# A change to a kernel

A Trainium2 kernel in raw Bass. Each change is traced through the code before it is run; then its result is given, and at the end why.

## The inputs

From the reference program:

~~~python
D_MODEL = 1024
BATCH = 1
SEQ = 512
DEPTH = 2
D_MIX = D_MODEL
A_WIDTH = D_MIX // 2
B_WIDTH = D_MIX - A_WIDTH
A_HEADS = 4
A_HEAD_DIM = A_WIDTH // A_HEADS
CHUNK = 128
B_HEADS = 4
B_VAL_DIM = B_WIDTH // B_HEADS
B_KEY_DIM = B_VAL_DIM // 2
QK_WIDTH = B_HEADS * B_KEY_DIM
GATE_RANK = 16
GATE_NORMALIZER = 16.0
N_IN = 2 * A_WIDTH + 2 * QK_WIDTH + 2 * B_WIDTH + 2 * GATE_RANK
D_FF = 2816
CONV_WIDTH = 3
EPS = 1e-6
kernel_name = "hybrid_gmlp_gla_convffn_encoder"
_drawn_inputs = setup_inputs
def setup_inputs(seed: int = 0) -> dict:
    key = jax.random.key(seed)
    ks = jax.random.split(key, 20)
    f32 = jnp.float32
    nrm = lambda k, shape, scale: jax.random.normal(k, shape, f32) * scale
    return {
        "x": nrm(ks[0], (BATCH, SEQ, D_MODEL), 1.0),
        "g_mix": 1.0 + nrm(ks[1], (DEPTH, D_MODEL), 0.02),
        "w_in": nrm(ks[2], (DEPTH, D_MODEL, N_IN), D_MODEL ** -0.5),
        "w_s": nrm(ks[3], (DEPTH, A_HEADS, CHUNK, CHUNK), CHUNK ** -0.5),
        "b_s": 1.0 + nrm(ks[4], (DEPTH, A_HEADS, CHUNK), 0.1),
        "ln_g": 1.0 + nrm(ks[5], (DEPTH, A_HEADS, A_HEAD_DIM), 0.02),
        "ln_b": nrm(ks[6], (DEPTH, A_HEADS, A_HEAD_DIM), 0.02),
        "w_gate_f": nrm(ks[7], (DEPTH, GATE_RANK, QK_WIDTH), GATE_RANK ** -0.5),
        "b_gate_f": nrm(ks[8], (DEPTH, QK_WIDTH), 0.1),
        "w_gate_b": nrm(ks[9], (DEPTH, GATE_RANK, QK_WIDTH), GATE_RANK ** -0.5),
        "b_gate_b": nrm(ks[10], (DEPTH, QK_WIDTH), 0.1),
        "g_gla": 1.0 + nrm(ks[11], (DEPTH, B_HEADS, B_VAL_DIM), 0.02),
        "w_out": nrm(ks[12], (DEPTH, D_MIX, D_MODEL), D_MIX ** -0.5),
        "g_ffn": 1.0 + nrm(ks[13], (DEPTH, D_MODEL), 0.02),
        "w_up": nrm(ks[14], (DEPTH, D_MODEL, 2 * D_FF), D_MODEL ** -0.5),
        "conv_w": nrm(ks[15], (DEPTH, CONV_WIDTH, 2 * D_FF), CONV_WIDTH ** -0.5),
        "conv_b": nrm(ks[16], (DEPTH, 2 * D_FF), 0.02),
        "w_down": nrm(ks[17], (DEPTH, D_FF, D_MODEL), D_FF ** -0.5),
        "g_final": 1.0 + nrm(ks[18], (D_MODEL,), 0.02),
    }
def setup_inputs(seed=0):
    import zlib
    import numpy as np
    out = dict(_drawn_inputs(seed))
    spreads = {}
    factors = {'ln_g': 4.7,
     'ln_b': 4.745,
     'b_gate_f': 3.6,
     'b_gate_b': 3.343,
     'g_gla': 5.315,
     'g_ffn': 2.988,
     'conv_b': 3.093,
     'g_final': 2.906}
    for name, (base, spread) in spreads.items():
        noise = np.random.default_rng([zlib.crc32(name.encode()), seed]).standard_normal(out[name].shape)
        drawn = base * np.exp(spread * noise) if base else spread * noise
        out[name] = __import__('jax').numpy.asarray(drawn.astype(out[name].dtype))
    for name, factor in factors.items():
        out[name] = (out[name] * factor).astype(out[name].dtype)
    return out
~~~

## The kernel

This version passes the check below. Parts that the changes do not touch are left out, as marked.

~~~python
from contextlib import ExitStack
import concourse.bass as bass
from concourse import mybir
F32 = mybir.dt.float32
F32R = mybir.dt.float32r
U32 = mybir.dt.uint32
ALU = mybir.AluOpType
AXIS = mybir.AxisListType
ACT = mybir.ActivationFunctionType
P = 128
D, S, DEPTH = 1024, 512, 2
KT = D // P
CH = S // P
HEADS, DK = 4, 64
RANK = 16
DFF = 2816
FT = DFF // P
FULL_PARTS = 2
LAST_TILES = FT - FULL_PARTS * KT
EPS = 1e-6
RING = 4
SLAB = KT * P
N_K, N_Q, N_VB, N_VA, N_U, N_G, N_OUT = 0, 2, 4, 8, 12, 16, 20
N_FFN = N_OUT + KT
PART = 3 * KT
N_LAST = N_FFN + FULL_PARTS * PART
NS = N_LAST + 2 * LAST_TILES + KT
assert NS % RING == 0 and N_FFN % RING == 0 and N_LAST % RING == 0 and LAST_TILES % 2 == 0
HALVES = (slice(0, S // 2), slice(S // 2, S))
TAIL = (KT - 2, KT - 1)
SIDE = (["rankT", "spread", "sum"]
        + [f"keys{c}" for c in range(4)] + [f"state{s}" for s in range(3)]
        + [f"mix{h}" for h in range(4)] + [f"turned{h}" for h in range(4)]
        + ["ffn_spread"])
NSIDE = len(SIDE)
PAIRED = {f"score_{d}{h}": (2 * h + "fb".index(d) + 2) % RING for h in range(4) for d in "fb"}
# ... lines 37 to 40 left out
X_GROUPS = ((0,), (1,), (2,), (3,), (4, 5), (6, 7))
W_PARTS = (slice(0, 2 * P), slice(2 * P, 4 * P), slice(4 * P, SLAB))
def encoder(nc, xT, slabs, rank_w, gate_w, gate_b, spatial_w, spatial_b, ln_gb, gains, gla_gain, conv, consts, outT):
    with ExitStack() as ctx:
        def sb(name, shape, dt=F32):
            return ctx.enter_context(nc.sbuf_tensor(name, shape, dt))
        def sem(name):
            return ctx.enter_context(nc.semaphore(name))
# ... lines 49 to 51 left out
        feat_hi = sb("feat_hi", [P, 4 * S], F32R)
        feat_lo = sb("feat_lo", [P, 4 * S], F32R)
        with nc.sbuf_tensor("u", [P, 4 * S], F32) as u:
            pass
        feat2_hi = sb("feat2_hi", [P, 4 * S], F32R)
        with nc.sbuf_tensor("va", [P, 4 * S], F32) as va:
            pass
        feat2_lo = sb("feat2_lo", [P, 4 * S], F32R)
        w_raw = sb("w_raw", [P, RING * SLAB])
        w_hi = sb("w_hi", [P, RING * SLAB], F32R)
        w_lo = sb("w_lo", [P, RING * SLAB], F32R)
        arena = sb("arena", [P, 23 * S])
        rstdT = sb("rstdT", [P, S])
        ssq = sb("ssq", [P, S])
        rankT = sb("rankT", [P, S])
        rank_raw = sb("rank_raw", [P, (DEPTH + 1) * KT * 2 * RANK])
        RW = KT * 2 * RANK
        rank_split = sb("rank_split", [P, KT * P], F32R)
# ... lines 70 to 76 left out
        conv_sb = sb("conv_sb", [P, DEPTH * FT * 8])
# ... lines 78 to 92 left out
        ident, after = (consts_sb[:, i * P:(i + 1) * P] for i in range(2))
        def slot(i, n=1):
            return arena[:, i * S:(i + n) * S]
        kT, qT = [slot(0), slot(1)], [slot(2), slot(3)]
        A = [slot(h) for h in range(4)]
# ... lines 98 to 104 left out
        g = ki
        sq = [slot(12 + i) for i in range(8)]
        vb = [slot(16 + t) for t in range(4)]
        mt = vb
        state = arena[:, 20 * S:23 * S].rearrange("p (s d r e) -> p s d r e", s=3, d=2, r=2)
        z = [slot(i) for i in range(4)]
        acc = [ctx.enter_context(nc.psum_tensor(f"acc{i}", [P, S], F32)) for i in range(RING)]
        side_banks = [ctx.enter_context(nc.psum_tensor(f"side{i}", [P, S], F32)) for i in range(RING)]
        y = [bank[:, :] for bank in side_banks]
        silu_of = [y[0], y[2]]
        gated = [y[1], y[3]]
        ssq_part = side_banks[2][:, :]
        side_at = {name: i for i, name in enumerate(SIDE)}
        def side(name):
            return side_banks[PAIRED[name] if name in PAIRED else side_at[name] % RING]
        def half_bank(half, m):
            return acc[(m + 2 * half) % RING]
        last_sum = [acc[3], acc[2]]
        last_spread = [side_banks[1][:, HALVES[0]], side_banks[0][:, HALVES[1]]]
        def featT(hi, k):
            if k < 4:
                return (feat_hi if hi else feat_lo)[:, k * S:(k + 1) * S]
            return (feat2_hi if hi else feat2_lo)[:, (k - 4) * S:(k - 3) * S]
        def rank_part(lo):
            return rank_split[:, :].rearrange("p (k copy two r) -> p k copy two r", k=KT, copy=2, two=2)[:, :, :, lo, :]
# ... lines 130 to 140 left out
        raw_loaded = [sem(f"raw_loaded{i}") for i in range(RING)]
        hi_done, lo_done = sem("hi_done"), sem("lo_done")
        group_used = sem("group_used")
        acc_ready = sem("acc_ready")
# ... lines 145 to 176 left out
        feat_hi_done, feat_ready = sem("feat_hi_done"), sem("feat_ready")
        x_done = sem("x_done")
        y_ready, centre_done, taps_done = sem("y_ready"), sem("centre_done"), sem("taps_done")
        silu_done, gated_done = sem("silu_done"), sem("gated_done")
        final_done, out_stored = sem("final_done"), sem("out_stored")
        half_ready, x_half_done = sem("half_ready"), sem("x_half_done")
        sq_half_done, ssq_half_done = sem("sq_half_done"), sem("ssq_half_done")
        waits_passed = sem("waits_passed")
        NF = KT + FT
        NX = 4 * KT
        NY = 2 * FT
        def on_its_own(eng):
            eng.sem_inc(waits_passed, 1)
        def load_x(eng, g):
            first, n = X_GROUPS[g][0], len(X_GROUPS[g])
            rows = xT[first * P:(first + n) * P, :].rearrange("(k p) s -> p k s", p=P)
            eng.dma_start(x[:, first * S:(first + n) * S].rearrange("p (k s) -> p k s", k=n),
                          rows).then_inc(x_loaded[g], 16)
        block = ctx.enter_context(nc.Block())
        @block.sync
        def _(sp):
            def load_slab(L, q, j):
                sp.wait_ge(lo_done, L * NS + q * RING + (j + 1))
                sp.dma_start(w_raw[:, j * SLAB:(j + 1) * SLAB],
                             slabs[bass.ds(L * NS + q * RING + j, 1), :, :].rearrange("o p n -> (o p) n")
                             ).then_inc(raw_loaded[j], 16)
            def load_part(j, part):
                w = W_PARTS[part]
# ... lines 205 to 248 left out
        def _(pool):
            pool.memset(ones, 1.0).then_inc(ones_set, 1)
            pool.memset(eps[:, :], EPS).then_inc(lo_done, RING)
            for j, part in ((0, 0), (1, 0), (0, 1), (1, 1), (0, 2), (1, 2)):
                w = slice(j * SLAB + W_PARTS[part].start, j * SLAB + W_PARTS[part].stop)
                if part < 2:
                    pool.wait_ge(hi_part[j], part + 1)
                else:
                    pool.wait_ge(hi_done, j + 1)
                pool.tensor_tensor(w_lo[:, w], w_raw[:, w], w_hi[:, w].bitcast(F32),
                                   ALU.subtract).then_inc(lo_part[j] if part < 2 else lo_done, 1)
            pool.wait_ge(xg_ready, KT)
            for j in (2, 3):
                w = slice(j * SLAB, (j + 1) * SLAB)
                pool.wait_ge(hi_done, j + 1)
                pool.tensor_tensor(w_lo[:, w], w_raw[:, w], w_hi[:, w].bitcast(F32),
                                   ALU.subtract).then_inc(lo_done, 1)
            with pool.Fori(1, DEPTH * NS // RING) as q:
                for j in range(RING):
                    w = slice(j * SLAB, (j + 1) * SLAB)
                    pool.wait_ge(hi_done, q * RING + (j + 1))
                    pool.tensor_tensor(w_lo[:, w], w_raw[:, w], w_hi[:, w].bitcast(F32),
                                       ALU.subtract).then_inc(lo_done, 1)
        @block.scalar
        def _(act):
            def split_hi(j):
                w = slice(j * SLAB, (j + 1) * SLAB)
                act.activation(w_hi[:, w], w_raw[:, w], ACT.Copy).then_inc(hi_done, 1)
            def split_after(L, n):
                act.wait_ge(raw_loaded[n % RING], 16 * (L * (NS // RING)) + 16 * (n // RING + 2))
                split_hi(n % RING)
            def gain_hi(m, r):
                act.activation(xg_hi[:, bass.ds(m * S, S)], x[:, bass.ds(m * S, S)], ACT.Copy,
                               scale=gains_sb[:, bass.ds(r * KT + m, 1)]).then_inc(xg_hi_done, 1)
            def square(m, r, buffer):
                act.activation(sq[buffer], x[:, bass.ds(m * S, S)], ACT.Square).then_inc(sq_done, 1)
            def emit(m, j, r, x_count, final_norm_after):
                act.wait_ge(*x_count)
                on_its_own(act)
                if not final_norm_after:
                    gain_hi(m, r)
                act.wait_ge(ssq_added, r * KT + m - 1)
                on_its_own(act)
                square(m, r, j % 2)
                if final_norm_after:
                    with act.If(r < 2 * DEPTH):
                        gain_hi(m, r)
# ... lines 296 to 344 left out
            with act.Fori(0, DEPTH) as L:
# ... lines 346 to 482 left out
                def up_quad(slab, tile, feat):
                    for b in range(2):
                        f = L * FT + tile + b
                        for v in range(2):
                            j = 2 * b + v
                            coef = (f * 2 + v) * 4
                            act.wait_ge(y_ready, f * 2 + v + 1)
                            on_its_own(act)
                            act.activation(z[j], y[j], ACT.Identity,
                                           scale=conv_sb[:, bass.ds(coef + 1, 1)],
                                           bias=conv_sb[:, bass.ds(coef + 3, 1)]).then_inc(centre_done, 1)
                            act.wait_ge(raw_loaded[j], 16 * (L * (NS // RING)) + 4 * slab + 32)
                            split_hi(j)
                            if v == 0:
                                act.wait_ge(taps_done, f * 4 + 2)
                                act.activation(silu_of[b], z[j], ACT.Silu).then_inc(silu_done, 1)
                        act.wait_ge(gated_done, f + 1)
                        on_its_own(act)
                        act.activation(feat(b), gated[b], ACT.Copy).then_inc(feat_hi_done, 1)
                def down(slab):
                    with act.Fori(0, KT // RING) as q:
                        for j in range(RING):
                            act.wait_ge(acc_ready, L * NS + slab + q * RING + (j + 1))
                            act.wait_ge(raw_loaded[j], 16 * (L * (NS // RING)) + 4 * slab + 16 * q + 32)
                            split_hi(j)
                def last_down(slab, m, next_first):
                    j = m % RING
                    act.wait_ge(acc_ready, L * NS + slab + (m + 1))
                    with act.If(L * NS + (slab + m + RING) < DEPTH * NS):
                        act.wait_ge(raw_loaded[j], 16 * (L * (NS // RING)) + 4 * slab + 16 * (m // RING) + 32)
                        split_hi(j)
                    emit(m, j, L * 2 + 2, (x_done, L * NX + (m + NX - KT + 1 + RING)), not next_first)
                with act.Fori(0, FULL_PARTS) as part:
                    for half, dst in ((0, feat_hi), (1, feat2_hi)):
                        with act.Fori(0, 2) as q:
                            up_quad(part * PART + q * RING + (N_FFN + half * 8), part * KT + q * 2 + half * 4,
                                    lambda b: dst[:, bass.ds(q * (2 * S) + b * S, S)])
                    down(part * PART + (N_FFN + 2 * KT))
                for q in range(LAST_TILES // 2):
                    up_quad(N_LAST + q * RING, FULL_PARTS * KT + 2 * q, lambda b: featT(True, 2 * q + b))
                act.activation(ln_std[:, 0:1], ones[:, 0:1], ACT.Sqrt)
                for m in range(KT):
                    if m in TAIL:
                        with act.If(L < DEPTH - 1):
# ... lines 527 to 548 left out
        def _(dve):
# ... lines 550 to 589 left out
            with dve.Fori(0, DEPTH) as L:
# ... lines 591 to 755 left out
                def add_to_x(n, m, j):
                    dve.wait_ge(acc_ready, n + 1)
                    dve.tensor_tensor(x[:, bass.ds(m * S, S)], x[:, bass.ds(m * S, S)], acc[j][:, :],
                                      ALU.add).then_inc(x_done, 1)
# ... lines 760 to 766 left out
                def up_quad(slab, tile, feat, feat_lo_of):
                    def low_part(b):
                        dve.wait_ge(feat_hi_done, L * NF + tile + (b + KT + 1))
                        dve.tensor_tensor(feat_lo_of(b), gated[b], feat(b).bitcast(F32),
                                          ALU.subtract).then_inc(feat_ready, 1)
                    for b in range(2):
                        f = L * FT + tile + b
                        for v in range(2):
                            j = 2 * b + v
                            coef = (f * 2 + v) * 4
                            dve.wait_ge(acc_ready, L * NS + slab + (j + 1))
                            dve.tensor_tensor(y[j], acc[j][:, :], rstdT[:, :],
                                              ALU.mult).then_inc(y_ready, 1)
                            if b == 1 and v == 0:
                                low_part(0)
                            dve.wait_ge(centre_done, f * 2 + v + 1)
                            dve.wait_ge(y_ready, f * 2 + v + 1)
                            for tap, to, of in ((0, z[j][:, 1:S], y[j][:, 0:S - 1]),
                                                (2, z[j][:, 0:S - 1], y[j][:, 1:S])):
                                dve.scalar_tensor_tensor(out=to, in0=of,
                                                         scalar=conv_sb[:, bass.ds(coef + tap, 1)], in1=to,
                                                         op0=ALU.mult, op1=ALU.add).then_inc(taps_done, 1)
                                dve.wait_ge(taps_done, f * 4 + (2 * v + tap // 2 + 1))
                        dve.wait_ge(silu_done, f + 1)
                        dve.tensor_tensor(gated[b], silu_of[b], z[2 * b + 1], ALU.mult).then_inc(gated_done, 1)
                    low_part(1)
                with dve.Fori(0, FULL_PARTS) as part:
                    for half, hi, lo in ((0, feat_hi, feat_lo), (1, feat2_hi, feat2_lo)):
                        with dve.Fori(0, 2) as q:
                            up_quad(part * PART + q * RING + (N_FFN + half * 8), part * KT + q * 2 + half * 4,
                                    lambda b: hi[:, bass.ds(q * (2 * S) + b * S, S)],
                                    lambda b: lo[:, bass.ds(q * (2 * S) + b * S, S)])
                    with dve.Fori(0, KT // RING) as q:
                        for j in range(RING):
                            add_to_x(L * NS + part * PART + q * RING + (N_FFN + 2 * KT + j), q * RING + j, j)
                for q in range(LAST_TILES // 2):
                    up_quad(N_LAST + q * RING, FULL_PARTS * KT + 2 * q, lambda b: featT(True, 2 * q + b),
                            lambda b: featT(False, 2 * q + b))
                def last_down(m):
                    add_to_x(L * NS + (m + N_LAST + 2 * LAST_TILES), m, m % RING)
                    if m in TAIL:
                        gain_lo(m, L * 2 + 2)
                    add_square(m, L * 2 + 2, m % 2)
                    if m not in TAIL:
                        with dve.If(L < DEPTH - 1):
                            gain_lo(m, L * 2 + 2)
# ... lines 813 to 862 left out
        def _(pe):
# ... lines 864 to 873 left out
            def feat(k):
                return featT(True, k), featT(False, k)
            def project(j, source, blocks=KT, ready=None):
                for k in range(blocks):
                    if ready is not None:
                        pe.wait_ge(ready[0], ready[1] + (k + 1))
                    last = three(acc[j][:, :], w_block(j, k * P), source(k), k == 0, k == blocks - 1)
                last.then_inc(acc_ready, 1)
            def project_pair(source, blocks, ready):
                early = blocks - 2
                for k, j in ([(k, j) for j in range(2) for k in range(early)]
                             + [(k, j) for k in range(early, blocks) for j in range(2)]):
                    if j == 0:
                        pe.wait_ge(ready[0], ready[1] + (k + 1))
                    last = three(acc[j][:, :], w_block(j, k * P), source(k), k == 0, k == blocks - 1)
                    if k == blocks - 1:
                        last.then_inc(acc_ready, 1)
# ... lines 891 to 904 left out
            for L in range(DEPTH):
# ... lines 906 to 958 left out
                def token_major(n0, s, bank_free=None):
                    slab_wait(n0 + s)
                    for kk in range(2):
                        k = 2 * s + kk
                        for t in range(CH):
                            if k == 0:
                                pe.wait_ge(*bank_free(t))
                            (wh, wl), (ah, al) = w_block(s, kk * S, S), xg(k, t * P, P)
                            pe.matmul(acc[t][:, :], ah, wh, start=(k == 0), stop=False)
                            pe.matmul(acc[t][:, :], al, wh, start=False, stop=False)
                            last = pe.matmul(acc[t][:, :], ah, wl, start=False, stop=(k == KT - 1))
                            if k == KT - 1:
                                last.then_inc(acc_ready, 1)
                    if s < 3:
                        last.then_inc(group_used, 1)
# ... lines 974 to 1095 left out
                def up_first(slab, x_before, with_scale):
                    for j in range(RING):
# ... lines 1098 to 1100 left out
                        if with_scale and j == 0:
                            pe.wait_ge(o_gated, L * 4 + 2)
                            pe.wait_ge(ssq_added, (L * 2 + 2) * KT)
                            spread("ffn_spread", ssq[:, :])
                def up_rest(slab, y_before, quads):
                    with pe.Fori(1, quads) as q:
                        for j in range(RING):
                            pe.wait_ge(lo_done, L * NS + q * RING + (slab + j + 1 + RING))
                            pe.wait_ge(y_ready, L * NY + q * RING + (y_before + j + 1 - RING))
                            project(j, xg)
                def down_tile(j, q, slab, x_before, y_before, blocks, feats):
                    pe.wait_ge(lo_done, L * NS + q * RING + (slab + j + 1 + RING))
                    pe.wait_ge(y_ready, L * NY + (y_before + j + 1))
                    pe.wait_ge(x_done, L * NX + q * (j + 1) + (x_before + RING))
                    if j == 1:
                        project_pair(feat, blocks, (feat_ready, L * NF + feats))
                    else:
                        project(j, feat, blocks)
                for part in range(FULL_PARTS + 1):
                    tiles = KT if part < FULL_PARTS else LAST_TILES
                    slab = N_FFN + part * PART
                    up_first(slab, part * KT, part == 0)
                    up_rest(slab, part * 2 * KT, tiles // 2)
                    places = (slab + 2 * tiles, (part + 1) * KT, part * 2 * KT + 2 * tiles - RING, tiles,
                              (part + 1) * KT)
                    if part < FULL_PARTS:
                        with pe.Fori(0, KT // RING) as q:
                            for j in (1, 2, 3):
                                down_tile(j, q, *places)
                    else:
                        for j in (1, 2, 3):
                            down_tile(j, 0, *places)
                        down_tile(1, 1, *places)
                        if L < DEPTH - 1:
                            for j in (2, 3):
                                down_tile(j, 1, *places)
            def half_tile(half, m, blocks):
                j, w = m % RING, HALVES[half]
                n = (DEPTH - 1) * NS + N_LAST + 2 * LAST_TILES + m
                if half == 0:
                    pe.wait_ge(lo_done, n + 1 + RING)
                pe.wait_ge(x_done, (DEPTH - 1) * NX + 3 * KT + m + 2 * half - RING + 1 + RING)
                for k in blocks:
                    last = three(half_bank(half, m)[:, w], w_block(j, k * P), (feat(k)[0][:, w], feat(k)[1][:, w]),
# ... lines 1145 to 1169 left out
def kernel(x, g_mix, w_in, w_s, b_s, ln_g, ln_b, w_gate_f, b_gate_f, w_gate_b, b_gate_b,
# ... lines 1171 to 1177 left out
     g_gla, w_out, g_ffn, w_up, conv_w, conv_b, w_down, g_final) = ins
    f32 = np.float32
    def channel_major(w, rows, col):
        t = len(rows) // P
        out = np.zeros((P, SLAB), f32)
        out[:, :t * P] = w[rows.start:rows.stop, col:col + P].reshape(t, P, P).transpose(1, 0, 2).reshape(P, t * P)
        return out
    def token_major(w, s, col):
        return w[2 * s * P:2 * (s + 1) * P, col:col + S].reshape(2, P, S).transpose(1, 0, 2).reshape(P, SLAB)
    A_W = B_W = 512
    QK = HEADS * DK
    U, VA, Q, K, VB, G = 0, A_W, 2 * A_W, 2 * A_W + QK, 2 * A_W + 2 * QK, 2 * A_W + 2 * QK + B_W
    R = G + B_W
    every = range(0, D)
    slabs = []
    for l in range(DEPTH):
# ... lines 1194 to 1198 left out
        slabs += [channel_major(w_out[l], every, m * P) for m in range(KT)]
        for first in range(0, FT, KT):
            tiles = range(first, min(first + KT, FT))
            for f in tiles:
                slabs += [channel_major(w_up[l], every, f * P), channel_major(w_up[l], every, DFF + f * P)]
            rows = range(tiles.start * P, tiles.stop * P)
            slabs += [channel_major(w_down[l], rows, m * P) for m in range(KT)]
    slabs = np.stack(slabs)
    gate = np.zeros((DEPTH, P, 2 * QK), f32)
    for rows in range(0, P, 2 * RANK):
        gate[:, rows:rows + RANK, :QK] = w_gate_f
        gate[:, rows + RANK:rows + 2 * RANK, QK:] = w_gate_b
    gate_bias = np.concatenate([b_gate_f, b_gate_b], 1).reshape(DEPTH * 4, P).T
# ... lines 1212 to 1230 left out
    args = [nc.dram_tensor(n, a.shape, F32, kind="ExternalInput").ap() for n, a in arrays.items()]
    args.append(nc.dram_tensor("outT", (D, S), F32, kind="ExternalOutput").ap())
# ... lines 1233 to 1236 left out
~~~

## The check

Each version is built for the chip and then run in the instruction-level simulator with its race detector on. The run must end, and the outputs must be finite and agree with the reference within bounds. A version can fail by a data race, a semaphore race, a deadlock, NaN or inf, wrong values, a read of memory that it has not written, or a refusal by the build. The simulator fills memory that was never written with NaN and refuses most reads of bytes that still belong to an earlier tile.

## Change 1, to the kernel above

~~~diff
--- before.py
+++ after.py
@@ -27,6 +27,9 @@
 NS = N_LAST + 2 * LAST_TILES + KT
 assert NS % RING == 0 and N_FFN % RING == 0 and N_LAST % RING == 0 and LAST_TILES % 2 == 0
 HALVES = (slice(0, S // 2), slice(S // 2, S))
+H = S // 2
+KP = KT // 2
+QUADS = KT // RING
 TAIL = (KT - 2, KT - 1)
 SIDE = (["rankT", "spread", "sum"]
         + [f"keys{c}" for c in range(4)] + [f"state{s}" for s in range(3)]
@@ -60,7 +63,13 @@
         w_raw = sb("w_raw", [P, RING * SLAB])
         w_hi = sb("w_hi", [P, RING * SLAB], F32R)
         w_lo = sb("w_lo", [P, RING * SLAB], F32R)
-        arena = sb("arena", [P, 23 * S])
+        with nc.sbuf_tensor("arena", [P, 23 * S], F32) as arena:
+            pass
+        sb("arena_first", [P, 8 * S])
+        t_hi = sb("t_hi", [P, KP * 3 * H], F32R)
+        t_lo = sb("t_lo", [P, KP * 3 * H], F32R)
+        sb("arena_last", [P, 3 * S])
+        sum_s2 = sb("sum_s2", [P, SLAB])
         rstdT = sb("rstdT", [P, S])
         ssq = sb("ssq", [P, S])
         rankT = sb("rankT", [P, S])
@@ -108,6 +117,8 @@
         mt = vb
         state = arena[:, 20 * S:23 * S].rearrange("p (s d r e) -> p s d r e", s=3, d=2, r=2)
         z = [slot(i) for i in range(4)]
+        sum_s1, sum_s4 = slot(4, 2), slot(6, 2)
+        t_raw, even_copy = slot(20, 2), slot(22)[:, 0:H]
         acc = [ctx.enter_context(nc.psum_tensor(f"acc{i}", [P, S], F32)) for i in range(RING)]
         side_banks = [ctx.enter_context(nc.psum_tensor(f"side{i}", [P, S], F32)) for i in range(RING)]
         y = [bank[:, :] for bank in side_banks]
@@ -181,12 +192,20 @@
         final_done, out_stored = sem("final_done"), sem("out_stored")
         half_ready, x_half_done = sem("half_ready"), sem("x_half_done")
         sq_half_done, ssq_half_done = sem("sq_half_done"), sem("ssq_half_done")
+        hi_sum, lo_sum, sum_done = sem("hi_sum"), sem("lo_sum"), sem("sum_done")
+        unit_done, unit_added = sem("unit_done"), sem("unit_added")
+        even_copied, t2_done, t_done = sem("even_copied"), sem("t2_done"), sem("t_done")
+        t_hi_done, t_ready = sem("t_hi_done"), sem("t_ready")
         waits_passed = sem("waits_passed")
         NF = KT + FT
         NX = 4 * KT
         NY = 2 * FT
         def on_its_own(eng):
             eng.sem_inc(waits_passed, 1)
+        def raw(j):
+            return w_raw[:, j * SLAB:(j + 1) * SLAB]
+        def quad_at(L, part, g):
+            return L * (FULL_PARTS * QUADS) + part * QUADS + g, part * PART + (N_FFN + 2 * KT + g * RING)
         def load_x(eng, g):
             first, n = X_GROUPS[g][0], len(X_GROUPS[g])
             rows = xT[first * P:(first + n) * P, :].rearrange("(k p) s -> p k s", p=P)
@@ -263,12 +282,39 @@
                 pool.wait_ge(hi_done, j + 1)
                 pool.tensor_tensor(w_lo[:, w], w_raw[:, w], w_hi[:, w].bitcast(F32),
                                    ALU.subtract).then_inc(lo_done, 1)
-            with pool.Fori(1, DEPTH * NS // RING) as q:
-                for j in range(RING):
-                    w = slice(j * SLAB, (j + 1) * SLAB)
-                    pool.wait_ge(hi_done, q * RING + (j + 1))
-                    pool.tensor_tensor(w_lo[:, w], w_raw[:, w], w_hi[:, w].bitcast(F32),
-                                       ALU.subtract).then_inc(lo_done, 1)
+            def low_slabs(L, first, end):
+                with pool.Fori(L * (NS // RING) + first // RING, L * (NS // RING) + end // RING) as q:
+                    for j in range(RING):
+                        pool.wait_ge(hi_done, q * RING + (j + 1))
+                        low(j, raw(j)).then_inc(lo_done, 1)
+            def low(slot_of, source):
+                w = slice(slot_of * SLAB, (slot_of + 1) * SLAB)
+                return pool.tensor_tensor(w_lo[:, w], source, w_hi[:, w].bitcast(F32), ALU.subtract)
+            def low_quad(L, part, g):
+                n, slab = quad_at(L, part, g)
+                pool.wait_ge(hi_sum, 3 * n + 1)
+                low(0, raw(0)).then_inc(lo_sum, 1)
+                pool.wait_ge(hi_sum, 3 * n + 2)
+                low(1, sum_s1).then_inc(lo_sum, 1)
+                pool.wait_ge(hi_done, L * NS + slab + 1)
+                pool.wait_ge(sum_done, 4 * n + 4)
+                low(2, sum_s2[:, :]).then_inc(lo_done, 1)
+                pool.wait_ge(hi_sum, 3 * n + 3)
+                low(3, raw(2)).then_inc(lo_sum, 1)
+                pool.wait_ge(hi_done, L * NS + slab + 2)
+                low(0, raw(1)).then_inc(lo_done, 1)
+                pool.wait_ge(hi_done, L * NS + slab + 3)
+                low(1, sum_s4).then_inc(lo_done, 1)
+                pool.wait_ge(hi_done, L * NS + slab + 4)
+                low(2, raw(3)).then_inc(lo_done, 1)
+            for L in range(DEPTH):
+                before = RING if L == 0 else 0
+                for part in range(FULL_PARTS):
+                    low_slabs(L, before, N_FFN + part * PART + 2 * KT)
+                    for g in range(QUADS):
+                        low_quad(L, part, g)
+                    before = N_FFN + (part + 1) * PART
+                low_slabs(L, before, NS)
         @block.scalar
         def _(act):
             def split_hi(j):
@@ -499,12 +545,73 @@
                         act.wait_ge(gated_done, f + 1)
                         on_its_own(act)
                         act.activation(feat(b), gated[b], ACT.Copy).then_inc(feat_hi_done, 1)
-                def down(slab):
-                    with act.Fori(0, KT // RING) as q:
-                        for j in range(RING):
-                            act.wait_ge(acc_ready, L * NS + slab + q * RING + (j + 1))
-                            act.wait_ge(raw_loaded[j], 16 * (L * (NS // RING)) + 4 * slab + 16 * q + 32)
-                            split_hi(j)
+                def up_pair(slab, tile, stage, even, odd, t_of, split):
+                    f = L * FT + tile
+                    for b in range(2):
+                        for v in range(2):
+                            j = 2 * b + v
+                            coef = ((f + b) * 2 + v) * 4
+                            act.wait_ge(y_ready, (f + b) * 2 + v + 1)
+                            on_its_own(act)
+                            act.activation(z[j], y[j], ACT.Identity,
+                                           scale=conv_sb[:, bass.ds(coef + 1, 1)],
+                                           bias=conv_sb[:, bass.ds(coef + 3, 1)]).then_inc(centre_done, 1)
+                            split(j)
+                            if j == 2:
+                                act.wait_ge(t_done, stage * 2 + 1)
+                                on_its_own(act)
+                                act.activation(even(H), t_raw[:, 0:H], ACT.Copy).then_inc(t_hi_done, 1)
+                            if v == 0:
+                                act.wait_ge(taps_done, (f + b) * 4 + 2)
+                                act.activation(silu_of[b], z[j], ACT.Silu).then_inc(silu_done, 1)
+                        if b == 0:
+                            act.wait_ge(gated_done, f + 1)
+                            act.activation(even_copy, gated[0][:, 0:H], ACT.Copy).then_inc(even_copied, 1)
+                            act.activation(even(0), gated[0][:, 0:H], ACT.Copy).then_inc(feat_hi_done, 1)
+                    act.wait_ge(t_done, stage * 2 + 2)
+                    on_its_own(act)
+                    act.activation(odd, gated[1], ACT.Copy).then_inc(feat_hi_done, 1)
+                    act.activation(t_of, t_raw[:, H:4 * H], ACT.Copy).then_inc(t_hi_done, 1)
+                def raw_at(j, slab):
+                    act.wait_ge(raw_loaded[j], 16 * (L * (NS // RING)) + 4 * slab + 16)
+                def unit_hi(slot_of, source, done):
+                    act.activation(w_hi[:, slot_of * SLAB:(slot_of + 1) * SLAB], source, ACT.Copy).then_inc(done, 1)
+                def first_units(n, slab, j):
+                    if j == 0:
+                        raw_at(0, slab)
+                        unit_hi(0, raw(0), hi_sum)
+                    elif j == 1:
+                        act.wait_ge(sum_done, 4 * n + 1)
+                        unit_hi(1, sum_s1, hi_sum)
+                    elif j == 2:
+                        act.wait_ge(sum_done, 4 * n + 2)
+                        unit_hi(2, sum_s2[:, :], hi_done)
+                    else:
+                        raw_at(2, slab)
+                        unit_hi(3, raw(2), hi_sum)
+                def last_units(n, slab):
+                    act.wait_ge(unit_done, 7 * n + 1)
+                    act.wait_ge(sum_done, 4 * n + 4)
+                    unit_hi(0, raw(1), hi_done)
+                    act.wait_ge(unit_done, 7 * n + 2)
+                    unit_hi(1, sum_s4, hi_done)
+                    act.wait_ge(unit_done, 7 * n + 3)
+                    unit_hi(2, raw(3), hi_done)
+                def down_quads(part):
+                    n, slab = quad_at(L, part, 0)
+                    last_units(n, slab)
+                    act.wait_ge(unit_done, 7 * n + 5)
+                    first_units(n + 1, slab + RING, 0)
+                    first_units(n + 1, slab + RING, 1)
+                    act.wait_ge(unit_done, 7 * n + 6)
+                    first_units(n + 1, slab + RING, 3)
+                    act.wait_ge(unit_done, 7 * n + 7)
+                    first_units(n + 1, slab + RING, 2)
+                    last_units(n + 1, slab + RING)
+                    for j in range(RING):
+                        act.wait_ge(unit_done, 7 * n + (12, 13, 14, 14)[j])
+                        raw_at(j, slab + 2 * RING)
+                        split_hi(j)
                 def last_down(slab, m, next_first):
                     j = m % RING
                     act.wait_ge(acc_ready, L * NS + slab + (m + 1))
@@ -513,11 +620,21 @@
                         split_hi(j)
                     emit(m, j, L * 2 + 2, (x_done, L * NX + (m + NX - KT + 1 + RING)), not next_first)
                 with act.Fori(0, FULL_PARTS) as part:
-                    for half, dst in ((0, feat_hi), (1, feat2_hi)):
-                        with act.Fori(0, 2) as q:
-                            up_quad(part * PART + q * RING + (N_FFN + half * 8), part * KT + q * 2 + half * 4,
-                                    lambda b: dst[:, bass.ds(q * (2 * S) + b * S, S)])
-                    down(part * PART + (N_FFN + 2 * KT))
+                    def stage_of(half, dst, q, split):
+                        up_pair(part * PART + q * RING + (N_FFN + half * 8), part * KT + q * 2 + half * 4,
+                                L * (FULL_PARTS * KP) + part * KP + q + half * 2,
+                                lambda at: dst[:, bass.ds(q * (2 * S) + at, H)], dst[:, bass.ds(q * (2 * S) + S, S)],
+                                t_hi[:, bass.ds((q + half * 2) * (3 * H), 3 * H)], split)
+                    def next_slab(half, q):
+                        def split(j):
+                            raw_at(j, part * PART + q * RING + (N_FFN + half * 8 + RING))
+                            split_hi(j)
+                        return split
+                    with act.Fori(0, 2) as q:
+                        stage_of(0, feat_hi, q, next_slab(0, q))
+                    stage_of(1, feat2_hi, 0, next_slab(1, 0))
+                    stage_of(1, feat2_hi, 1, lambda j: first_units(*quad_at(L, part, 0), j))
+                    down_quads(part)
                 for q in range(LAST_TILES // 2):
                     up_quad(N_LAST + q * RING, FULL_PARTS * KT + 2 * q, lambda b: featT(True, 2 * q + b))
                 act.activation(ln_std[:, 0:1], ones[:, 0:1], ACT.Sqrt)
@@ -790,15 +907,126 @@
                         dve.wait_ge(silu_done, f + 1)
                         dve.tensor_tensor(gated[b], silu_of[b], z[2 * b + 1], ALU.mult).then_inc(gated_done, 1)
                     low_part(1)
+                def up_pair(slab, tile, stage, hi, lo, t_at, sums, added):
+                    f = L * FT + tile
+                    def scale(j):
+                        dve.wait_ge(acc_ready, L * NS + slab + (j + 1))
+                        dve.tensor_tensor(y[j], acc[j][:, :], rstdT[:, :], ALU.mult).then_inc(y_ready, 1)
+                    def taps(b, v):
+                        j = 2 * b + v
+                        coef = ((f + b) * 2 + v) * 4
+                        dve.wait_ge(centre_done, (f + b) * 2 + v + 1)
+                        dve.wait_ge(y_ready, (f + b) * 2 + v + 1)
+                        for tap, to, of in ((0, z[j][:, 1:S], y[j][:, 0:S - 1]),
+                                            (2, z[j][:, 0:S - 1], y[j][:, 1:S])):
+                            dve.scalar_tensor_tensor(out=to, in0=of,
+                                                     scalar=conv_sb[:, bass.ds(coef + tap, 1)], in1=to,
+                                                     op0=ALU.mult, op1=ALU.add).then_inc(taps_done, 1)
+                            dve.wait_ge(taps_done, (f + b) * 4 + (2 * v + tap // 2 + 1))
+                    def gate(b):
+                        dve.wait_ge(silu_done, f + b + 1)
+                        dve.tensor_tensor(gated[b], silu_of[b], z[2 * b + 1], ALU.mult).then_inc(gated_done, 1)
+                    t1, t2, t3, t4 = (t_raw[:, i * H:(i + 1) * H] for i in range(4))
+                    scale(0)
+                    taps(0, 0)
+                    if sums is not None:
+                        sums(1)
+                        sums(2)
+                    scale(1)
+                    taps(0, 1)
+                    gate(0)
+                    if sums is not None:
+                        sums(4)
+                        sums(3)
+                    scale(2)
+                    dve.wait_ge(feat_hi_done, L * NF + tile + (KT + 1))
+                    dve.tensor_tensor(lo(0, H), gated[0][:, 0:H], hi(0, H).bitcast(F32),
+                                      ALU.subtract).then_inc(feat_ready, 1)
+                    dve.wait_ge(even_copied, stage + 1)
+                    dve.tensor_tensor(t1, gated[0][:, H:S], even_copy, ALU.subtract).then_inc(t_done, 1)
+                    taps(1, 0)
+                    dve.wait_ge(t_hi_done, stage * 2 + 1)
+                    dve.tensor_tensor(lo(H, H), t1, hi(H, H).bitcast(F32), ALU.subtract).then_inc(t_ready, 1)
+                    scale(3)
+                    taps(1, 1)
+                    gate(1)
+                    dve.wait_ge(gated_done, f + 2)
+                    dve.tensor_tensor(t2, gated[1][:, H:S], t1, ALU.subtract).then_inc(t2_done, 1)
+                    dve.wait_ge(t2_done, stage + 1)
+                    dve.tensor_tensor(t3, t2, gated[0][:, 0:H], ALU.subtract)
+                    dve.tensor_tensor(t4, gated[1][:, 0:H], t2, ALU.subtract).then_inc(t_done, 1)
+                    if added is not None:
+                        added()
+                    dve.wait_ge(feat_hi_done, L * NF + tile + (KT + 2))
+                    dve.tensor_tensor(lo(S, S), gated[1], hi(S, S).bitcast(F32), ALU.subtract).then_inc(feat_ready, 1)
+                    dve.wait_ge(t_hi_done, stage * 2 + 2)
+                    dve.tensor_tensor(t_lo[:, t_at], t_raw[:, H:4 * H], t_hi[:, t_at].bitcast(F32),
+                                      ALU.subtract).then_inc(t_ready, 1)
+                def sums_of(part, g):
+                    n, slab = quad_at(L, part, g)
+                    def loaded(j):
+                        dve.wait_ge(raw_loaded[j], 16 * (L * (NS // RING)) + 4 * slab + 16)
+                    def make(which):
+                        if which == 1:
+                            loaded(1)
+                            loaded(3)
+                            if g:
+                                dve.wait_ge(lo_sum, 3 * n - 1)
+                            dve.tensor_tensor(sum_s1, raw(1), raw(3), ALU.add).then_inc(sum_done, 1)
+                        elif which == 2:
+                            loaded(0)
+                            dve.wait_ge(sum_done, 4 * n + 1)
+                            if g:
+                                dve.wait_ge(lo_done, L * NS + slab + 1)
+                            dve.tensor_tensor(sum_s2[:, :], sum_s1, raw(0), ALU.subtract).then_inc(sum_done, 1)
+                        elif which == 4:
+                            loaded(2)
+                            dve.wait_ge(sum_done, 4 * n + 2)
+                            if g:
+                                dve.wait_ge(lo_done, L * NS + slab + 3)
+                            dve.tensor_tensor(sum_s4, raw(2), sum_s2[:, :], ALU.subtract).then_inc(sum_done, 1)
+                        else:
+                            dve.tensor_tensor(raw(1), raw(0), raw(1), ALU.subtract).then_inc(sum_done, 1)
+                    return make
+                def add_unit(g, i, half, bank, n_units, done, before=None):
+                    if before is not None:
+                        dve.wait_ge(unit_added, before)
+                    dve.wait_ge(unit_done, n_units)
+                    to = x[:, g * RING * S:(g + 1) * RING * S].rearrange("p (r i s) -> p r i s", r=2, i=2)
+                    to = to[:, :, i, half * H:(half + 1) * H]
+                    dve.tensor_tensor(to, to, acc[bank][:, :].rearrange("p (r s) -> p r s", r=2),
+                                      ALU.add).then_inc(done, 1)
                 with dve.Fori(0, FULL_PARTS) as part:
-                    for half, hi, lo in ((0, feat_hi, feat_lo), (1, feat2_hi, feat2_lo)):
-                        with dve.Fori(0, 2) as q:
-                            up_quad(part * PART + q * RING + (N_FFN + half * 8), part * KT + q * 2 + half * 4,
-                                    lambda b: hi[:, bass.ds(q * (2 * S) + b * S, S)],
-                                    lambda b: lo[:, bass.ds(q * (2 * S) + b * S, S)])
-                    with dve.Fori(0, KT // RING) as q:
-                        for j in range(RING):
-                            add_to_x(L * NS + part * PART + q * RING + (N_FFN + 2 * KT + j), q * RING + j, j)
+                    def stage_of(half, hi, lo, q, sums=None, added=None):
+                        up_pair(part * PART + q * RING + (N_FFN + half * 8), part * KT + q * 2 + half * 4,
+                                L * (FULL_PARTS * KP) + part * KP + q + half * 2,
+                                lambda at, n: hi[:, bass.ds(q * (2 * S) + at, n)],
+                                lambda at, n: lo[:, bass.ds(q * (2 * S) + at, n)],
+                                bass.ds((q + half * 2) * (3 * H), 3 * H), sums, added)
+                    n, _ = quad_at(L, part, 0)
+                    with dve.Fori(0, 2) as q:
+                        stage_of(0, feat_hi, feat_lo, q)
+                    stage_of(1, feat2_hi, feat2_lo, 0)
+                    stage_of(1, feat2_hi, feat2_lo, 1, sums_of(part, 0),
+                             lambda: add_unit(0, 0, 0, 0, 7 * n + 1, unit_added))
+                    add_unit(0, 1, 1, 1, 7 * n + 2, unit_added)
+                    add_unit(0, 0, 1, 0, 7 * n + 3, unit_added)
+                    add_unit(0, 0, 1, 1, 7 * n + 4, x_done, 3 * n + 3)
+                    add_unit(0, 1, 1, 0, 7 * n + 5, x_done, 3 * n + 2)
+                    make = sums_of(part, 1)
+                    make(1)
+                    add_unit(0, 0, 0, 2, 7 * n + 6, x_done, 3 * n + 1)
+                    make(2)
+                    make(4)
+                    make(3)
+                    add_unit(0, 1, 0, 0, 7 * n + 7, x_done)
+                    add_unit(1, 0, 0, 3, 7 * n + 8, unit_added)
+                    add_unit(1, 1, 1, 2, 7 * n + 9, unit_added)
+                    add_unit(1, 0, 1, 3, 7 * n + 10, unit_added)
+                    add_unit(1, 0, 0, 1, 7 * n + 11, x_done, 3 * n + 4)
+                    add_unit(1, 1, 1, 3, 7 * n + 12, x_done, 3 * n + 5)
+                    add_unit(1, 0, 1, 2, 7 * n + 13, x_done, 3 * n + 6)
+                    add_unit(1, 1, 0, 3, 7 * n + 14, x_done)
                 for q in range(LAST_TILES // 2):
                     up_quad(N_LAST + q * RING, FULL_PARTS * KT + 2 * q, lambda b: featT(True, 2 * q + b),
                             lambda b: featT(False, 2 * q + b))
@@ -1116,6 +1344,85 @@
                         project_pair(feat, blocks, (feat_ready, L * NF + feats))
                     else:
                         project(j, feat, blocks)
+                def unit(bank, slot_of, pairs, moving, first):
+                    for k in pairs:
+                        for r in range(2):
+                            a = slot_of * SLAB + r * (SLAB // 2) + k * P
+                            xh, xl = moving(k)
+                            out = acc[bank][:, r * H:(r + 1) * H]
+                            pe.matmul(out, w_hi[:, a:a + P], xh, start=(first and k == 0 and r == 0), stop=False,
+                                      skip_group_check=True)
+                            pe.matmul(out, w_hi[:, a:a + P], xl, start=False, stop=False, skip_group_check=True)
+                            last = pe.matmul(out, w_lo[:, a:a + P], xh, start=False, stop=(k == KP - 1),
+                                             skip_group_check=True)
+                    return last
+                def part_of(odd, half):
+                    def moving(k):
+                        w = slice(half * H, (half + 1) * H)
+                        return tuple(featT(hi, 2 * k + odd)[:, w] for hi in (True, False))
+                    return moving
+                def t_part(i):
+                    def moving(k):
+                        a = k * 3 * H + (i - 2) * H
+                        return t_hi[:, a:a + H], t_lo[:, a:a + H]
+                    return moving
+                b11, t1, b21, b22 = part_of(0, 0), part_of(0, 1), part_of(1, 0), part_of(1, 1)
+                t2, t3, t4 = t_part(2), t_part(3), t_part(4)
+                every_pair = range(KP)
+                def down_quads(part):
+                    n, slab = quad_at(L, part, 0)
+                    feats = L * NF + KT + part * KT
+                    stages = 2 * KP * (L * FULL_PARTS + part)
+                    ys = L * NY + part * 2 * KT + 2 * KT - RING
+                    xs = L * NX + RING + KT + part * KT
+                    pe.wait_ge(lo_sum, 3 * n + 1)
+                    pe.wait_ge(y_ready, ys + 1)
+                    pe.wait_ge(feat_ready, feats + KT - 1)
+                    unit(0, 0, every_pair, b11, True).then_inc(unit_done, 1)
+                    pe.wait_ge(lo_sum, 3 * n + 2)
+                    pe.wait_ge(y_ready, ys + 2)
+                    pe.wait_ge(t_ready, stages + 2 * KP - 1)
+                    unit(1, 1, every_pair, t1, True).then_inc(unit_done, 1)
+                    pe.wait_ge(lo_sum, 3 * n + 3)
+                    pe.wait_ge(y_ready, ys + 3)
+                    unit(2, 3, range(0, 2), b21, True)
+                    pe.wait_ge(lo_done, L * NS + slab + 1 + RING)
+                    pe.wait_ge(unit_added, 3 * n + 1)
+                    unit(0, 2, range(0, 3), t2, False)
+                    pe.wait_ge(t_ready, stages + 2 * KP)
+                    unit(0, 2, range(3, 4), t2, False).then_inc(unit_done, 1)
+                    pe.wait_ge(lo_done, L * NS + slab + 3 + RING)
+                    pe.wait_ge(unit_added, 3 * n + 2)
+                    pe.wait_ge(feat_ready, feats + KT)
+                    unit(1, 1, every_pair, b22, False).then_inc(unit_done, 1)
+                    pe.wait_ge(unit_added, 3 * n + 3)
+                    unit(0, 0, every_pair, t3, False).then_inc(unit_done, 1)
+                    unit(2, 3, range(2, 4), b21, False).then_inc(unit_done, 1)
+                    pe.wait_ge(lo_done, L * NS + slab + 4 + RING)
+                    pe.wait_ge(x_done, xs + 2)
+                    unit(0, 2, every_pair, t4, False).then_inc(unit_done, 1)
+                    pe.sem_inc(acc_ready, RING)
+                    n, slab, xs = n + 1, slab + RING, xs + RING
+                    pe.wait_ge(lo_sum, 3 * n + 1)
+                    pe.wait_ge(y_ready, ys + 4)
+                    unit(3, 0, every_pair, b11, True).then_inc(unit_done, 1)
+                    pe.wait_ge(lo_sum, 3 * n + 2)
+                    pe.wait_ge(x_done, xs - RING + 3)
+                    unit(2, 1, every_pair, t1, True).then_inc(unit_done, 1)
+                    pe.wait_ge(lo_done, L * NS + slab + 1 + RING)
+                    pe.wait_ge(unit_added, 3 * n + 1)
+                    unit(3, 2, every_pair, t2, False).then_inc(unit_done, 1)
+                    pe.wait_ge(lo_sum, 3 * n + 3)
+                    unit(1, 3, every_pair, b21, True).then_inc(unit_done, 1)
+                    pe.wait_ge(lo_done, L * NS + slab + 2 + RING)
+                    pe.wait_ge(unit_added, 3 * n + 3)
+                    unit(3, 0, every_pair, t3, False).then_inc(unit_done, 1)
+                    pe.wait_ge(lo_done, L * NS + slab + 3 + RING)
+                    unit(2, 1, every_pair, b22, False).then_inc(unit_done, 1)
+                    pe.wait_ge(lo_done, L * NS + slab + 4 + RING)
+                    pe.wait_ge(x_done, xs + 2)
+                    unit(3, 2, every_pair, t4, False).then_inc(unit_done, 1)
+                    pe.sem_inc(acc_ready, RING)
                 for part in range(FULL_PARTS + 1):
                     tiles = KT if part < FULL_PARTS else LAST_TILES
                     slab = N_FFN + part * PART
@@ -1124,9 +1431,7 @@
                     places = (slab + 2 * tiles, (part + 1) * KT, part * 2 * KT + 2 * tiles - RING, tiles,
                               (part + 1) * KT)
                     if part < FULL_PARTS:
-                        with pe.Fori(0, KT // RING) as q:
-                            for j in (1, 2, 3):
-                                down_tile(j, q, *places)
+                        down_quads(part)
                     else:
                         for j in (1, 2, 3):
                             down_tile(j, 0, *places)
@@ -1184,6 +1489,9 @@
         return out
     def token_major(w, s, col):
         return w[2 * s * P:2 * (s + 1) * P, col:col + S].reshape(2, P, S).transpose(1, 0, 2).reshape(P, SLAB)
+    def quad_major(w, rows, m):
+        v = w[rows.start:rows.stop, m * P:(m + RING) * P].reshape(KP, 2, P, 2, 2, P)
+        return [v[:, odd, :, :, i].transpose(1, 2, 0, 3).reshape(P, SLAB) for odd in range(2) for i in range(2)]
     A_W = B_W = 512
     QK = HEADS * DK
     U, VA, Q, K, VB, G = 0, A_W, 2 * A_W, 2 * A_W + QK, 2 * A_W + 2 * QK, 2 * A_W + 2 * QK + B_W
@@ -1202,7 +1510,11 @@
             for f in tiles:
                 slabs += [channel_major(w_up[l], every, f * P), channel_major(w_up[l], every, DFF + f * P)]
             rows = range(tiles.start * P, tiles.stop * P)
-            slabs += [channel_major(w_down[l], rows, m * P) for m in range(KT)]
+            if len(tiles) == KT:
+                for m in range(0, KT, RING):
+                    slabs += quad_major(w_down[l], rows, m)
+            else:
+                slabs += [channel_major(w_down[l], rows, m * P) for m in range(KT)]
     slabs = np.stack(slabs)
     gate = np.zeros((DEPTH, P, 2 * QK), f32)
     for rows in range(0, P, 2 * RANK):
~~~

### Trace

1. Hunks in order.
- Constants H=256, KP=4, QUADS=2.
- `arena` becomes an overlay: `arena_first` 8S, `t_hi` 6S, `t_lo` 6S, `arena_last` 3S. `sum_s2` is a new 1024-column buffer.
- `sum_s1`, `sum_s4` take slots 4-5 and 6-7. `t_raw` takes slots 20-21, `even_copy` half of slot 22.
- Ten semaphores, with helpers `raw` and `quad_at`.
- Pool: `low_slabs` and `low_quad` replace one loop.
- Scalar: `up_pair`, `first_units`, `last_units`, `down_quads`.
- Vector: `up_pair`, `sums_of`, `add_unit`.
- PE: `unit` and `down_quads` on banks acc[0..3].
- Host: `quad_major`.

2. Layout. 8S+6S+6S+3S = 23S, and KP\*3\*H = 3072 = 6S, so the overlay has the arena's length; `t_hi` covers slots 8-13 and `t_lo` slots 14-19. Do they meet `sq` (12-19) or `vb` (16-19)? In the full FFN parts only z (slots 0-3) is used from the printed names. Squares come back in `last_down`, after PE has finished the units. PE waits for `ssq_added` before the first up slab, so the old squares are consumed. The slots of lines 98 to 104 are left out; not guessed. `sum_s2` adds 4 KiB; the total cannot be formed.

3. Algebra. `quad_major` reshapes rows to (k, odd, p) and columns to (r, i, c). Its order (odd, i) gives slab0=A11, slab1=A21, slab2=A12, slab3=A22, stored as p,(r,k,c), matching `r * (SLAB // 2) + k * P`.
S1=raw1+raw3, S2=S1-raw0, S4=raw2-S2, S3=raw0-raw1.
t1=B12-B11, t2=B22-t1, t3=t2-B11=B22-B12. t4 is B21-t2, the negative of the usual term. Does the sign hurt? C21 = M1+M6+M7-A22(t2-B21) becomes a plain addition with A22·t4, which is what bank 0 accumulates. The sign is right.

4. Destinations, first quad.
- Unit 1: A11·b11 in bank 0, added to (i=0, half 0).
- Unit 2: S1·t1 in bank 1, added to C22.
- Unit 3 adds S2·t2 in bank 0, giving M1+M6 for C12.
- Unit 4 adds S4·b22 in bank 1, M5+M3 for C12.
- Unit 5 adds S3·t3 in bank 0, for C22.
- Unit 6: A12·b21 in bank 2, for C11.
- Unit 7 adds A22·t4 in bank 0, for C21.

All four blocks are complete. The second quad does the same with banks 3, 2, 3, 1, 3, 2, 3 for units 8-14, and `add_unit` names banks 3,2,3,1,3,2,3. They match.

5. PSUM bits. `start` is set only for `k == 0 and r == 0`. The r=1 half starts with start=False: does it add stale data? The Trainium skill's PSUM page says the first matmul with the flag clears the bits of the whole bank, and a later one overwrites where the bit is clear. So the second half is overwritten, then accumulated. Later units with `first` False add to the kept sum, as intended.

6. Bank order against Vector reads.
- Unit 3 on bank 0 waits `unit_added` 3n+1, the read of M1.
- Unit 4 on bank 1 waits 3n+2; unit 5 waits 3n+3.
- Unit 7 waits `x_done` xs+2, the C22 add that reads bank 0.
- Unit 9 on bank 2 waits the first quad's third `x_done`, the bank 2 read; unit 11's bank 1 was read at the first.
- Unit 10 waits 3n'+1. Units 12 and 13 sit behind 3n'+3, which includes the bank 2 read. Unit 14 waits the sixth `x_done`, a bank 3 read.

For reuse by the next up slab, bank 0 is last read at x_done 4, bank 1 at 5, bank 2 at 7, bank 3 at 8. The old order freed j at 5+j, so those thresholds remain safe; the waits in `up_first` are left out.

7. Weight slots.
- Slot 0: raw0, then raw1 (S3) after unit 1. Slot 1: S1, then S4 after unit 2. Slot 2: S2, then raw3 after unit 3. Slot 3: raw2.
- Next quad: slots 0 and 1 after unit 5 (unit 4 is earlier), slot 3 after 6, slot 2 after 7.
- Next up slab: `(12, 13, 14, 14)`.

All follow the last PE read. Pool's reads of `w_hi` precede `lo_sum`/`lo_done`, which PE waits on.

8. DMA reuse of raw. Loads into slot j follow the (j+1)th `lo_done` of the quad. The first comes from `low(2, sum_s2[:, :])` behind `pool.wait_ge(sum_done, 4 * n + 4)`, so raw0 is already read by S2, S3 and `low(0, raw(0))`. The second follows `low(0, raw(1))`. The third follows `low(1, sum_s4)`, later in Pool order than `low(3, raw(2))`. The fourth reads raw3. Does Pool FIFO cover earlier shares by other cores? The GPSIMD page warns that cores are not barriered between instructions. `low(3, raw(2))` increments before two further instructions; each core finishes its share in order and an instruction completes only when all eight have, so the later completion implies the earlier.

9. Sum buffers. `make(1)` for g=1 waits `lo_sum` 3n'-1 = 3n+2, the Pool read of S1. `make(2)` waits the first `lo_done` (S2 read), `make(4)` the third (S4 read). Scalar's reads precede Pool's through `hi_sum`/`hi_done`. For g=0 no wait is printed, but the raw load of the new slab follows many later `lo_done` counts. Ordered.

10. Deadlock trip, last stage, n=0. Vector: scale 0, taps, S1, S2, scale 1, taps, gate 0, S4, S3. Scalar: centre 0, raw0 high, SiLU, centre 1 (needs scale 1), S1 high. No mutual wait. Then scale 2, centre 2, S2 high, t1 high; Vector makes t1 before taps(1,0), as `even_copied` came first. After t4, Vector waits unit 1, which needs `lo_sum` 1, y 1 and `feat_ready` feats+7, the last even tile already posted. Units 2 and the start of b21 need t1 and `lo_sum` 3; Pool gets there through S2's high part and `sum_done` 4.
Between quads: `make(1)` needs raw3's reload, hence the fourth `lo_done`, after unit 3. Unit 7 needs only x_done 2, before `make(1)`. Scalar's slot 1 waits `make(1)`, slot 2 waits `make(2)`. Progress continues.

11. Feature stage hazards. `t3` has no increment, while `t4` carries `t_done`; the VectorE queue is strict FIFO per the PSUM page, and t4 follows t3 on the same datapath, so Scalar's read after the second `t_done` is behind both. RAW on Vector: t2 waits `gated_done` f+2, t3 and t4 wait `t2_done`; t1 is covered through `t_hi_done`. Every `tensor_tensor` has at most one PSUM input. Scalar reads y[1] while Vector writes y[2], and y[3] while Vector adds acc to x, so no shared bank.

12. `pe.sem_inc(acc_ready, RING)` can fire before the matmul ends. Who could be misled? Up's `acc_ready` counts are consumed by then: `feat_ready` feats+KT needs scale 3. The next waiter needs +8 and then a project's own increment, which is dispatched later. Safe.

13. Counts. N_FFN=28, PART=24, N_LAST=76, NS=96. `low_slabs` covers 4-44, quads 44-52, 52-68, quads 68-76, 76-96. `4 * slab + 16` equals 16·(slab/4+1). t_ready is 2 per stage, 8 per part.

14. In weighing, no fault follows from the printed lines. The riskiest new access is unit 7's accumulation into bank 0 under Vector reads, closed by `pe.wait_ge(x_done, xs + 2)`. Residual risk lies in left-out arena uses and space. Forecast: the version runs to the end and agrees.

Verdict before the run: it passes the check (chance of passing: 82 in 100).

### Result

The version passed the check. It also gave the right result on a Trainium2 chip.

## Why change 1 passed

A near version failed with a data race:

~~~text
RaceCondition: Single-core race (core 0)
READ(x) without proper synchronization with prior op WRITE(x) which is DVE instruction #288, but this READ is only synchronized with DVE instructions through #287.
Prior Instruction I-3501 : DVE TensorTensor wait:S[unit_done]>=R[DVE_tmp_3498] out=[dt.float32@x_set+256:[[4096, 128], [1024, 2], [1, 256]]] in=[dt.float32@x_set+256:[[4096, 128], [1024, 2], [1, 256]], dt.float32@acc0_set:[[512, 128], [1, 512]]] op=AluOpType.add  update:S[unit_added]++1
[cut]
~~~

From that version to this one:

~~~diff
--- before.py
+++ after.py
@@ -989,5 +989,7 @@
                             dve.tensor_tensor(raw(1), raw(0), raw(1), ALU.subtract).then_inc(sum_done, 1)
                     return make
-                def add_unit(g, i, half, bank, n_units, done):
+                def add_unit(g, i, half, bank, n_units, done, before=None):
+                    if before is not None:
+                        dve.wait_ge(unit_added, before)
                     dve.wait_ge(unit_done, n_units)
                     to = x[:, g * RING * S:(g + 1) * RING * S].rearrange("p (r i s) -> p r i s", r=2, i=2)
@@ -1010,9 +1012,9 @@
                     add_unit(0, 1, 1, 1, 7 * n + 2, unit_added)
                     add_unit(0, 0, 1, 0, 7 * n + 3, unit_added)
-                    add_unit(0, 0, 1, 1, 7 * n + 4, x_done)
-                    add_unit(0, 1, 1, 0, 7 * n + 5, x_done)
+                    add_unit(0, 0, 1, 1, 7 * n + 4, x_done, 3 * n + 3)
+                    add_unit(0, 1, 1, 0, 7 * n + 5, x_done, 3 * n + 2)
                     make = sums_of(part, 1)
                     make(1)
-                    add_unit(0, 0, 0, 2, 7 * n + 6, x_done)
+                    add_unit(0, 0, 0, 2, 7 * n + 6, x_done, 3 * n + 1)
                     make(2)
                     make(4)
@@ -1022,7 +1024,7 @@
                     add_unit(1, 1, 1, 2, 7 * n + 9, unit_added)
                     add_unit(1, 0, 1, 3, 7 * n + 10, unit_added)
-                    add_unit(1, 0, 0, 1, 7 * n + 11, x_done)
-                    add_unit(1, 1, 1, 3, 7 * n + 12, x_done)
-                    add_unit(1, 0, 1, 2, 7 * n + 13, x_done)
+                    add_unit(1, 0, 0, 1, 7 * n + 11, x_done, 3 * n + 4)
+                    add_unit(1, 1, 1, 3, 7 * n + 12, x_done, 3 * n + 5)
+                    add_unit(1, 0, 1, 2, 7 * n + 13, x_done, 3 * n + 6)
                     add_unit(1, 1, 0, 3, 7 * n + 14, x_done)
                 for q in range(LAST_TILES // 2):
~~~

The easiest place to break is the running sum that VectorE keeps in `x`. Six of the fourteen `add_unit` calls in a part reread a block that an earlier call of the same part wrote, on the same engine.

The near version's message gives the prior write as `out=[dt.float32@x_set+256:...` with `acc0_set` as input and `unit_added` as update. That is `add_unit(0, 0, 1, 0, 7 * n + 3, unit_added)`. The cut message does not name the reader; it is likely the next call, `add_unit(0, 0, 1, 1, 7 * n + 4, x_done, 3 * n + 3)`, on the same block.

Without `before`, that call waits only for `unit_done` 7n+4. PE posts that after waiting `unit_added` 3n+2, so it says nothing of the third add. The new `dve.wait_ge(unit_added, before)` with 3n+3 orders it. For the other five rereads, PE's own waits on `unit_added` (3n+3, 3n'+1, 3n'+3, where n' = n+1) already stand before the unit they wait for, so the extra waits there look redundant (not run).

The deciding rule comes from the message, which demands synchronization through #288. The Trainium skill's VectorE page agrees: the drain does not make a same-engine read-after-write safe.

The trace in hindsight. The forecast was right, but no step checked the risk that the near version exposes. Step 6 tests `unit_added` for banks only, and step 11's "RAW on Vector" covers t1 to t4 but not `x`; step 14 names bank 0 as riskiest.

False words: step 2, "only z (slots 0-3) is used": `sum_s1` and `sum_s4` use slots 4-7, `t_hi` and `t_lo` 8-19, `t_raw` 20-21, `even_copy` half of 22. Step 10, "Unit 7 needs only x_done 2": it also waits `lo_done` at `L * NS + slab + 4 + RING`. Step 2, "PE waits for `ssq_added` before the first up slab": in `up_first` that wait stands after left-out lines 1098 to 1100, the only place left for the `project` of slab j = 0, so it comes after that slab's matmuls are issued.

Steps 2 and 6 rested partly on left-out lines. The pass settles space, the arena doubts and the `t3` write without an increment for the simulator; the chip run is reported separately as right.

To carry over. When a change splits one accumulation into several adds to the same SBUF block on VectorE, check that each later add waits, directly or through another engine's wait, for the increment of the earlier add or of a later VectorE compute instruction, or stands behind an explicit drain, besides checking the PSUM banks.
